# Weight-unit loads issued as one DMA per 128-row chunk, with the high-part copies of the first two units waiting chunk by chunk

A Trainium2 kernel in raw Bass, reviewed for correctness before it was run.

## The reference

~~~python
import jax, jax.numpy as jnp
from jax import lax
import numpy as np
import math
D_MODEL = 2048
BATCH = 1
SEQ = 256
DEPTH = 1
PLE_DIM = 256
ATTN_HEADS = 16
ATTN_KV_HEADS = 4
ATTN_HEAD_DIM = 64
ATTN_GROUP = ATTN_HEADS // ATTN_KV_HEADS
ATTN_Q_WIDTH = ATTN_HEADS * ATTN_HEAD_DIM
ATTN_KV_WIDTH = ATTN_KV_HEADS * ATTN_HEAD_DIM
WINDOW = 128
ATTN_BLOCK = 128
ROPE_THETA = 10000.0
HGRN_WIDTH = D_MODEL // 2
HGRN_EXPAND = 128
HGRN_HEADS = HGRN_WIDTH // HGRN_EXPAND
HGRN_DK = HGRN_EXPAND
HGRN_DV = HGRN_WIDTH // HGRN_HEADS
HGRN_CHUNK = 64
D_FF = ((8 * D_MODEL + 3 * 256 - 1) // (3 * 256)) * 256
RMS_EPS = 1e-6
IN_SIZES = (ATTN_Q_WIDTH, ATTN_KV_WIDTH, ATTN_KV_WIDTH,
            HGRN_HEADS * HGRN_DK, HGRN_HEADS * HGRN_DK, HGRN_HEADS * HGRN_DV, HGRN_HEADS * HGRN_DV,
            D_MODEL, D_MODEL)
IN_WIDTH = sum(IN_SIZES)
def rms_norm(x, gain):
    xf = x.astype(jnp.float32)
    y = xf * lax.rsqrt(jnp.mean(xf * xf, axis=-1, keepdims=True) + RMS_EPS)
    return (y * gain.astype(jnp.float32)).astype(x.dtype)
def rotary(t, positions):
    half = t.shape[-1] // 2
    inv_freq = ROPE_THETA ** (-jnp.arange(half, dtype=jnp.float32) / half)
    ang = positions.astype(jnp.float32)[..., None] * inv_freq
    cos = jnp.cos(ang)[:, :, None, :]
    sin = jnp.sin(ang)[:, :, None, :]
    t1 = t[..., :half].astype(jnp.float32)
    t2 = t[..., half:].astype(jnp.float32)
    return jnp.concatenate([t1 * cos - t2 * sin, t2 * cos + t1 * sin], axis=-1).astype(t.dtype)
def sliding_window_attention(q, k, v, sinks):
    B, S, _, D = q.shape
    nb = S // ATTN_BLOCK
    qb = q.reshape(B, nb, ATTN_BLOCK, ATTN_KV_HEADS, ATTN_GROUP, D)
    def band(t):
        tp = jnp.pad(t, ((0, 0), (ATTN_BLOCK, 0), (0, 0), (0, 0)))
        tb = tp.reshape(B, nb + 1, ATTN_BLOCK, ATTN_KV_HEADS, D)
        return jnp.concatenate([tb[:, :-1], tb[:, 1:]], axis=2)
    kb, vb = band(k), band(v)
    scores = jnp.einsum('bnqhgd,bnkhd->bnhgqk', qb, kb,
                        preferred_element_type=jnp.float32) * (D ** -0.5)
    qi = jnp.arange(ATTN_BLOCK)[:, None] + ATTN_BLOCK
    ki = jnp.arange(2 * ATTN_BLOCK)[None, :]
    local = (ki <= qi) & (qi - ki < WINDOW)
    not_pad = (jnp.arange(nb) > 0)[:, None, None] | (ki >= ATTN_BLOCK)[None]
    valid = local[None] & not_pad
    scores = jnp.where(valid[None, :, None, None], scores, -jnp.inf)
    sink = jnp.broadcast_to(
        sinks.astype(jnp.float32).reshape(1, 1, ATTN_KV_HEADS, ATTN_GROUP, 1, 1),
        scores.shape[:-1] + (1,))
    probs = jax.nn.softmax(jnp.concatenate([scores, sink], axis=-1), axis=-1)[..., :-1]
    out = jnp.einsum('bnhgqk,bnkhd->bnqhgd', probs.astype(v.dtype), vb)
    return out.reshape(B, S, ATTN_HEADS * D)
def hgrn2_recurrence(q, f_logit, i, lb):
    B, S = q.shape[0], q.shape[1]
    nc = S // HGRN_CHUNK
    lb = lb.astype(jnp.float32)
    z = f_logit.astype(jnp.float32)
    log_f = jnp.log(lb + (1.0 - lb) * jax.nn.sigmoid(z))
    k = (1.0 - lb) * jax.nn.sigmoid(-z)
    qf = jax.nn.silu(q.astype(jnp.float32)) * (HGRN_DK ** -0.5)
    vf = i.astype(jnp.float32)
    def to_chunks(t):
        return t.reshape(B, nc, HGRN_CHUNK, HGRN_HEADS, t.shape[-1]).transpose(1, 0, 3, 2, 4)
    qc, kc, vc = to_chunks(qf), to_chunks(k), to_chunks(vf)
    bc = jnp.cumsum(to_chunks(log_f), axis=3)
    causal = jnp.tril(jnp.ones((HGRN_CHUNK, HGRN_CHUNK), dtype=bool))
    def step(state, inp):
        q_c, k_c, v_c, b_c = inp
        b_last = b_c[:, :, -1:, :]
        o_inter = jnp.einsum('bhtk,bhkv->bhtv', q_c * jnp.exp(b_c), state)
        diff = b_c[:, :, :, None, :] - b_c[:, :, None, :, :]
        decay = jnp.exp(jnp.where(causal[:, :, None], diff, -jnp.inf))
        scores = jnp.einsum('bhtk,bhsk,bhtsk->bhts', q_c, k_c, decay)
        o_intra = jnp.einsum('bhts,bhsv->bhtv', scores, v_c)
        new_state = (jnp.exp(b_last[:, :, 0, :])[..., None] * state
                     + jnp.einsum('bhsk,bhsv->bhkv', k_c * jnp.exp(b_last - b_c), v_c))
        return new_state, o_inter + o_intra
    state0 = jnp.zeros((B, HGRN_HEADS, HGRN_DK, HGRN_DV), jnp.float32)
    _, o = lax.scan(step, state0, (qc, kc, vc, bc))
    return o.transpose(1, 0, 3, 2, 4).reshape(B, S, HGRN_HEADS, HGRN_DV).astype(q.dtype)
def first_inputs(seed: int = 0) -> dict:
    key = jax.random.key(seed)
    ks = jax.random.split(key, 20)
    def dense(k, fan_in, fan_out):
        return jax.random.normal(k, (DEPTH, fan_in, fan_out), jnp.float32) * fan_in ** -0.5
    def gain(k, n):
        return 1.0 + 0.02 * jax.random.normal(k, (DEPTH, n), jnp.float32)
    return {
        "x": jax.random.normal(ks[0], (BATCH, SEQ, D_MODEL), jnp.float32),
        "p": jax.random.normal(ks[1], (DEPTH, BATCH, SEQ, PLE_DIM), jnp.float32),
        "positions": jnp.broadcast_to(jnp.arange(SEQ, dtype=jnp.int32), (BATCH, SEQ)),
        "g_mix_pre": gain(ks[2], D_MODEL),
        "w_in": dense(ks[3], D_MODEL, IN_WIDTH),
        "attn_sinks": jax.random.normal(ks[4], (DEPTH, ATTN_HEADS), jnp.float32),
        "hgrn_lb_logits": 0.5 * jax.random.normal(ks[5], (DEPTH + 1, HGRN_HEADS * HGRN_DK), jnp.float32),
        "hgrn_gnorm": gain(ks[6], HGRN_DV),
        "w_attn_branch": dense(ks[7], ATTN_Q_WIDTH, D_MODEL),
        "w_hgrn_branch": dense(ks[8], HGRN_HEADS * HGRN_DV, D_MODEL),
        "w_out": dense(ks[9], D_MODEL, D_MODEL),
        "g_mix_post": gain(ks[10], D_MODEL),
        "g_ffn_pre": gain(ks[11], D_MODEL),
        "w_gate_up": dense(ks[12], D_MODEL, 2 * D_FF),
        "w_down": dense(ks[13], D_FF, D_MODEL),
        "g_ffn_post": gain(ks[14], D_MODEL),
        "g_ple_pre": gain(ks[15], D_MODEL),
        "w_ple_gate": dense(ks[16], D_MODEL, D_MODEL),
        "w_ple_proj": dense(ks[17], PLE_DIM, D_MODEL),
        "g_ple_post": gain(ks[18], D_MODEL),
    }
def first_block(x, p, positions, g_mix_pre, w_in, attn_sinks, hgrn_lb_logits, hgrn_gnorm,
              w_attn_branch, w_hgrn_branch, w_out, g_mix_post, g_ffn_pre, w_gate_up, w_down,
              g_ffn_post, g_ple_pre, w_ple_gate, w_ple_proj, g_ple_post):
    B, S, _ = x.shape
    split_at = np.cumsum(IN_SIZES)[:-1].tolist()
    lb_all = jnp.cumsum(jax.nn.softmax(hgrn_lb_logits.astype(jnp.float32), axis=0), axis=0)
    for layer in range(DEPTH):
        h = rms_norm(x, g_mix_pre[layer])
        proj = h @ w_in[layer]
        aq, ak, av, hq, hf, hi, hg, gate_a, gate_b = jnp.split(proj, split_at, axis=-1)
        aq = rotary(aq.reshape(B, S, ATTN_HEADS, ATTN_HEAD_DIM), positions)
        ak = rotary(ak.reshape(B, S, ATTN_KV_HEADS, ATTN_HEAD_DIM), positions)
        av = av.reshape(B, S, ATTN_KV_HEADS, ATTN_HEAD_DIM)
        y_attn = sliding_window_attention(aq, ak, av, attn_sinks[layer])
        o = hgrn2_recurrence(hq.reshape(B, S, HGRN_HEADS, HGRN_DK),
                             hf.reshape(B, S, HGRN_HEADS, HGRN_DK),
                             hi.reshape(B, S, HGRN_HEADS, HGRN_DV),
                             lb_all[layer].reshape(HGRN_HEADS, HGRN_DK))
        o = rms_norm(o, hgrn_gnorm[layer]) * jax.nn.silu(hg.reshape(B, S, HGRN_HEADS, HGRN_DV))
        y_hgrn = o.reshape(B, S, HGRN_HEADS * HGRN_DV)
        merged = (jax.nn.sigmoid(gate_a) * (y_attn @ w_attn_branch[layer])
                  + jax.nn.sigmoid(gate_b) * (y_hgrn @ w_hgrn_branch[layer]))
        x = x + rms_norm(merged @ w_out[layer], g_mix_post[layer])
        h = rms_norm(x, g_ffn_pre[layer])
        gate, up = jnp.split(h @ w_gate_up[layer], 2, axis=-1)
        x = x + rms_norm((jax.nn.silu(gate) * up) @ w_down[layer], g_ffn_post[layer])
        ple_gate = jax.nn.sigmoid(rms_norm(x, g_ple_pre[layer]) @ w_ple_gate[layer])
        e = (p[layer].astype(x.dtype) @ w_ple_proj[layer]) * ple_gate
        x = x + rms_norm(e, g_ple_post[layer])
    return x
DEPTH_2 = 2
D_FOURIER = D_MODEL // 2
FOURIER_GROUPS = 8
FOURIER_GROUP_DIM = D_FOURIER // FOURIER_GROUPS
V_HEAD_DIM = 128
D_ATTN = D_MODEL // 2
N_HEADS = D_ATTN // V_HEAD_DIM
QK_NOPE_DIM = 128
QK_ROPE_DIM = 64
QK_HEAD_DIM = QK_NOPE_DIM + QK_ROPE_DIM
Q_LORA_RANK = D_MODEL // 4
KV_LORA_RANK = D_MODEL // 8
D_MIX = D_FOURIER + D_ATTN
IN_SPLITS = (D_FOURIER, D_FOURIER, Q_LORA_RANK, KV_LORA_RANK, QK_ROPE_DIM, D_ATTN)
D_IN = sum(IN_SPLITS)
Q_BLOCK = 128
NORM_EPS = 1e-6
DEEPNORM_ALPHA = (2 * DEPTH_2) ** 0.25
DEEPNORM_BETA = (8 * DEPTH_2) ** -0.25
def _layernorm(x, g=None, b=None):
    xf = x.astype(jnp.float32)
    mu = jnp.mean(xf, axis=-1, keepdims=True)
    var = jnp.mean(jnp.square(xf - mu), axis=-1, keepdims=True)
    y = (xf - mu) * lax.rsqrt(var + NORM_EPS)
    if g is not None:
        y = y * g.astype(jnp.float32) + b.astype(jnp.float32)
    return y.astype(x.dtype)
def _rmsnorm(x, g):
    xf = x.astype(jnp.float32)
    y = xf * lax.rsqrt(jnp.mean(jnp.square(xf), axis=-1, keepdims=True) + NORM_EPS)
    return (y * g.astype(jnp.float32)).astype(x.dtype)
def _rope_tables(positions, dtype):
    inv_freq = ROPE_THETA ** (-jnp.arange(0, QK_ROPE_DIM, 2, dtype=jnp.float32) / QK_ROPE_DIM)
    ang = positions.astype(jnp.float32)[..., None] * inv_freq
    return jnp.cos(ang).astype(dtype), jnp.sin(ang).astype(dtype)
def _apply_rope(x, cos, sin):
    x1, x2 = jnp.split(x, 2, axis=-1)
    return jnp.concatenate([x1 * cos - x2 * sin, x2 * cos + x1 * sin], axis=-1)
def _fourier_mix(u, w_fmix):
    B, S, _ = u.shape
    ug = u.reshape(B, S, FOURIER_GROUPS, FOURIER_GROUP_DIM).astype(jnp.float32)
    f = jnp.real(jnp.fft.fftn(ug, axes=(1, 3), norm="ortho")).astype(u.dtype)
    y = jnp.einsum("bsgc,gcd->bsgd", f, w_fmix)
    return y.reshape(B, S, D_FOURIER)
def _mla_attention(q_nope, q_rope, k_nope, k_rope, v):
    B, S, H, _ = q_nope.shape
    nb = S // Q_BLOCK
    scale = 1.0 / math.sqrt(QK_HEAD_DIM)
    qn = q_nope.reshape(B, nb, Q_BLOCK, H, QK_NOPE_DIM).transpose(1, 0, 2, 3, 4)
    qr = q_rope.reshape(B, nb, Q_BLOCK, H, QK_ROPE_DIM).transpose(1, 0, 2, 3, 4)
    def block(args):
        qn_b, qr_b = args
        s = (jnp.einsum("bqhd,bkhd->bhqk", qn_b, k_nope)
             + jnp.einsum("bqhr,bkr->bhqk", qr_b, k_rope)).astype(jnp.float32) * scale
        p = jax.nn.softmax(s, axis=-1).astype(v.dtype)
        return jnp.einsum("bhqk,bkhd->bqhd", p, v)
    o = lax.map(block, (qn, qr))
    return o.transpose(1, 0, 2, 3, 4).reshape(B, S, H * V_HEAD_DIM)
def second_inputs(seed: int = 0) -> dict:
    key = jax.random.key(seed)
    ks = jax.random.split(key, 16)
    f32 = jnp.float32
    x = jax.random.normal(ks[0], (BATCH, SEQ, D_MODEL), f32)
    c = jax.random.normal(ks[1], (BATCH, D_MODEL), f32)
    offs = jax.random.randint(ks[2], (BATCH, 1), 0, SEQ, dtype=jnp.int32)
    positions = (jnp.arange(SEQ, dtype=jnp.int32)[None, :] + offs).astype(jnp.int32)
    w_ada = jax.random.normal(ks[3], (DEPTH_2, D_MODEL, 3 * D_MODEL), f32) * D_MODEL ** -0.5
    b_ada = 0.02 * jax.random.normal(ks[4], (DEPTH_2, 3 * D_MODEL), f32)
    w_in = jax.random.normal(ks[5], (DEPTH_2, D_MODEL, D_IN), f32) * D_MODEL ** -0.5
    q_norm = 1.0 + 0.02 * jax.random.normal(ks[6], (DEPTH_2, Q_LORA_RANK), f32)
    w_q_b = jax.random.normal(ks[7], (DEPTH_2, Q_LORA_RANK, N_HEADS * QK_HEAD_DIM), f32) * Q_LORA_RANK ** -0.5
    kv_norm = 1.0 + 0.02 * jax.random.normal(ks[8], (DEPTH_2, KV_LORA_RANK), f32)
    w_kv_b = jax.random.normal(ks[9], (DEPTH_2, KV_LORA_RANK, N_HEADS * (QK_NOPE_DIM + V_HEAD_DIM)), f32) * KV_LORA_RANK ** -0.5
    w_fmix = jax.random.normal(ks[10], (DEPTH_2, FOURIER_GROUPS, FOURIER_GROUP_DIM, FOURIER_GROUP_DIM), f32) * FOURIER_GROUP_DIM ** -0.5
    w_out = jax.random.normal(ks[11], (DEPTH_2, D_MIX, D_MODEL), f32) * (D_MIX ** -0.5 * DEEPNORM_BETA)
    ln_g = 1.0 + 0.02 * jax.random.normal(ks[12], (DEPTH_2, D_MODEL), f32)
    ln_b = 0.02 * jax.random.normal(ks[13], (DEPTH_2, D_MODEL), f32)
    return {"x": x, "c": c, "positions": positions, "w_ada": w_ada, "b_ada": b_ada,
            "w_in": w_in, "q_norm": q_norm, "w_q_b": w_q_b, "kv_norm": kv_norm,
            "w_kv_b": w_kv_b, "w_fmix": w_fmix, "w_out": w_out, "ln_g": ln_g, "ln_b": ln_b}
def second_block(x, c, positions, w_ada, b_ada, w_in, q_norm, w_q_b, kv_norm, w_kv_b,
              w_fmix, w_out, ln_g, ln_b):
    B, S, D = x.shape
    cos, sin = _rope_tables(positions, x.dtype)
    cos_q, sin_q = cos[:, :, None, :], sin[:, :, None, :]
    c_act = jax.nn.silu(c)
    split_pts = list(np.cumsum(IN_SPLITS)[:-1])
    for l in range(DEPTH_2):
        mod = c_act @ w_ada[l] + b_ada[l]
        shift, scale, gate = jnp.split(mod, 3, axis=-1)
        h = _layernorm(x) * (1.0 + scale[:, None, :]) + shift[:, None, :]
        p = h @ w_in[l]
        u_f, z_f, cq, ckv, k_r, z_a = jnp.split(p, split_pts, axis=-1)
        y_f = _fourier_mix(u_f, w_fmix[l]) * jax.nn.silu(z_f)
        q = (_rmsnorm(cq, q_norm[l]) @ w_q_b[l]).reshape(B, S, N_HEADS, QK_HEAD_DIM)
        q_nope, q_rope = q[..., :QK_NOPE_DIM], _apply_rope(q[..., QK_NOPE_DIM:], cos_q, sin_q)
        kv = (_rmsnorm(ckv, kv_norm[l]) @ w_kv_b[l]).reshape(B, S, N_HEADS, QK_NOPE_DIM + V_HEAD_DIM)
        k_nope, v = kv[..., :QK_NOPE_DIM], kv[..., QK_NOPE_DIM:]
        k_rope = _apply_rope(k_r, cos, sin)
        y_a = _mla_attention(q_nope, q_rope, k_nope, k_rope, v) * jax.nn.silu(z_a)
        y = jnp.concatenate([y_f, y_a], axis=-1) @ w_out[l]
        x = _layernorm(DEEPNORM_ALPHA * x + gate[:, None, :] * y, ln_g[l], ln_b[l])
    return x
def setup_inputs(seed=0):
    out = dict(first_inputs(seed))
    for name, value in second_inputs(seed + 1).items():
        if name != "x":
            out[name + "_2"] = value
    return out
def reference(
    x, p, positions, g_mix_pre, w_in, attn_sinks, hgrn_lb_logits, hgrn_gnorm, w_attn_branch,
    w_hgrn_branch, w_out, g_mix_post, g_ffn_pre, w_gate_up, w_down, g_ffn_post, g_ple_pre,
    w_ple_gate, w_ple_proj, g_ple_post, c_2, positions_2, w_ada_2, b_ada_2, w_in_2, q_norm_2,
    w_q_b_2, kv_norm_2, w_kv_b_2, w_fmix_2, w_out_2, ln_g_2, ln_b_2,
):
    x = first_block(
        x, p, positions, g_mix_pre, w_in, attn_sinks, hgrn_lb_logits, hgrn_gnorm, w_attn_branch,
        w_hgrn_branch, w_out, g_mix_post, g_ffn_pre, w_gate_up, w_down, g_ffn_post, g_ple_pre,
        w_ple_gate, w_ple_proj, g_ple_post,
    )
    return second_block(
        x, c_2, positions_2, w_ada_2, b_ada_2, w_in_2, q_norm_2, w_q_b_2, kv_norm_2, w_kv_b_2,
        w_fmix_2, w_out_2, ln_g_2, ln_b_2,
    )
_drawn_inputs = setup_inputs
def setup_inputs(seed=0):
    import zlib
    import numpy as np
    out = dict(_drawn_inputs(seed))
    spreads = {}
    factors = {'attn_sinks': 3.077,
     'hgrn_gnorm': 3.795,
     'g_mix_post': 3.887,
     'g_ffn_pre': 3.934,
     'g_ffn_post': 5.387,
     'g_ple_pre': 8.0,
     'g_ple_post': 5.672,
     'b_ada_2': 8.0,
     'q_norm_2': 8.0,
     'w_q_b_2': 4.884,
     'kv_norm_2': 8.0}
    for name, (base, spread) in spreads.items():
        noise = np.random.default_rng([zlib.crc32(name.encode()), seed]).standard_normal(out[name].shape)
        drawn = base * np.exp(spread * noise) if base else spread * noise
        out[name] = __import__('jax').numpy.asarray(drawn.astype(out[name].dtype))
    for name, factor in factors.items():
        out[name] = (out[name] * factor).astype(out[name].dtype)
    return out
~~~

## The kernel before

This version passed the check below.

Parts that the change does not touch are left out, as marked.

~~~python
from collections import deque
from contextlib import ExitStack
from dataclasses import dataclass
import numpy as np
import concourse.bass as bass
from concourse import mybir
F32 = mybir.dt.float32
F32R = mybir.dt.float32r
I32 = mybir.dt.int32
ALU = mybir.AluOpType
ACTF = mybir.ActivationFunctionType
AX = mybir.AxisListType
P = 128
D = 2048
DFF = 5632
EPS = 1e-6
MAGIC = 12582912.0
ALPHA = 4.0 ** 0.25
TWO_PI = 2.0 * np.pi
C1 = 6.28125
C2 = float(np.float32(round((TWO_PI - C1) * 2.0 ** 21) / 2.0 ** 21))
C3 = float(TWO_PI - C1 - C2)
PI32 = 3.1415925
LEVELS = (64, 32, 16, 8, 4, 2, 1)
FPARTS = ((0, 4), (4, 8), (8, 11))
SCL = float(192 ** -0.5)
K_ID, K_U, K_AM, K_HM = 0, 128, 384, 768
K_LV = [K_HM + sum(128 // v for v in LEVELS[:n]) for n in range(len(LEVELS) + 1)]
K_IF = K_LV[-1]
K_MH = K_IF + 32
K_SG = K_MH + 4
K_N = K_SG + 2
TOKENS = [*range(128), *range(255, 127, -1)]
# ... lines 34 to 64 left out
class Block:
# ... lines 66 to 69 left out
    nk: int
    n0: int
    nw: int
    ph: str
    pair0: int = 0
# ... lines 75 to 77 left out
    g0: int = 0
    first: int = 0
    half: int = 0
    last: int = 0
    turned: bool = False
def plan():
    b = []
    def add(name, n, w, row0, nk, n0, nw, ph, pair0=0, **k):
        b.append(Block(name, n, w, row0, nk, n0, nw, ph, pair0, **k))
    for n in range(3):
        add("qkv", n, "w_in", 0, 16, 512 * n, 512, "H1")
# ... lines 89 to 129 left out
BLK = plan()
INDEX = {(b.name, b.n): i for i, b in enumerate(BLK)}
SLOTS = []
UNITS = []
for _i, _b in enumerate(BLK):
    _nu = _b.nk // 2
    _b.g0, _b.first = len(UNITS), len(SLOTS)
    UNITS += [(_i, u) for u in range(_nu)]
    _c = _nu - _b.split
# ... lines 139 to 144 left out
NS = len(SLOTS)
def blk(name, n=0):
    return BLK[INDEX[name, n]]
def slot(name, n=0, u=0):
    return blk(name, n).first + u
def done(name, n=0):
    return blk(name, n).last
# ... lines 152 to 154 left out
OP_LENT = {}
LENT = [("Y", -1, None, last_unit("qkv", 2), "Y1"),
# ... lines 157 to 159 left out
def most(t):
    if t < 8:
        return t + 2 + max(0, t - 4) // 2
    for b in BLK:
        if b.name in ("u0", "u1") and b.n == 0 and b.first <= t < b.first + 6:
            return b.g0 + t - b.first + 3
        if b.name in ("u0", "u1", "gate") and b.n == 0 and b.first <= t <= b.last:
            return b.g0 + t - b.first + 4
        if b.name == "wo0" and b.split and b.half < t <= b.last:
            return b.g0 + b.nk // 2 + 1 + (t == b.last)
# ... lines 170 to 174 left out
def splits():
    free = deque((("R", i), None, len(UNITS)) for i in range(4))
    place, at = [], {}
    lent = list(LENT)
    for t in range(-1, NS):
# ... lines 180 to 182 left out
        if t >= 0:
            b, u, ms = SLOTS[t]
            if 1 in ms:
                g = BLK[b].g0 + u
                pl, _, end = place[g]
                free.append((pl, g, end))
        n = 0
        at[t] = []
        while len(place) < min(len(UNITS), most(t)) and (n < 1 + (t % 3 == 0) or len(place) <= SLOTS[max(t, 0)][1] + BLK[SLOTS[max(t, 0)][0]].g0 + 2):
            while free and len(place) > free[0][2]:
                free.popleft()
            if not free:
                break
            at[t].append(len(place))
            place.append(free.popleft())
            n += 1
    assert len(place) == len(UNITS)
    return at, place
SPLIT_AT, PLACE = splits()
HELD = blk("wo0", 3).half + 1, blk("wo0", 3).last
# ... lines 203 to 219 left out
MOD_AFTER = modulation_after()
WINDOWS = [((16, 20, 24, 28), -1, 23, "start"),
# ... lines 222 to 225 left out
class Item:
    unit: int
    mod: int
    place: object
    prev: object
    why: str
ITEMS, ITEM_OF, MOD_ITEM, ITEMS_AT, WINDOW_LAST = [], {}, {}, {}, {}
# ... lines 233 to 261 left out
class Sig:
    def __init__(self, sem):
        self.sem, self.n, self.count, self.sure = sem, 0, {}, False
    def up(self, *key, by=1):
# ... lines 266 to 271 left out
        return self.sem, by
    def dma(self, *key):
        return self.up(*key, by=16)
    def at(self, *key):
# ... lines 276 to 300 left out
AHEAD, START, BEHIND = {}, {}, {}
LEAN = 10
# ... lines 303 to 442 left out
def program(nc, A, out):
    es = ExitStack()
    with es:
        def sb(name, shape, dt=F32):
            return es.enter_context(nc.sbuf_tensor(name, shape, dt))
        CST = sb("cst", [P, K_N])
        COLS = sb("cols", [P, 80])
        BCOL = sb("bcol", [P, 96])
        CCOL = sb("ccol", [P, 128])
        MOD = sb("mod", [P, 96])
        ROPE = sb("rope", [P, 2, 2, 2, 32])
        ST = sb("st", [P, 256])
        RAW = sb("raw", [P, 4, 1024])
        WH = sb("wh", [P, 4, 1024], F32R)
        WL = sb("wl", [P, 4, 1024], F32R)
        HH = sb("hh", [P, 16, 256], F32R)
        HL = sb("hl", [P, 16, 256], F32R)
        AH = sb("ah", [P, 16, 256], F32R)
        AL = sb("al", [P, 16, 256], F32R)
        AR = sb("arena", [P, 88 * 256])
        BANK = [es.enter_context(nc.psum_tensor(f"bank{i}", [P, 512], F32)) for i in range(8)]
        S = Sigs(lambda name: es.enter_context(nc.semaphore(name)))
        OPND = {"H": (HH, HL), "Y": (AH, AL)}
# ... lines 466 to 468 left out
        def two(off, size):
            return kb(off, size).rearrange("p (m n) -> p m n", m=2)
        def raw_at(place):
            kind, i = place
            return RAW[:, i, :] if kind == "raw" else kb(i, 4)
        def landed(place):
            return S.get(f"d_{place[0]}{place[1]}")
        def split_at(g):
            op, i = PLACE[g][0]
# ... lines 478 to 482 left out
        W = {}
# ... lines 484 to 489 left out
        IDN = CST[:, K_ID:K_ID + P]
        MH = CST[:, K_MH:K_MH + 4]
        SS = ST[:, 224:232].rearrange("p (m c) -> p m c", m=2)
        SINK, POS, GN = ST[:, 232:248], ST[:, 248:252], ST[:, 96:224]
        SSUM, RSTD = ST[:, 88:90], ST[:, 90:92]
        R1, NR1 = COLS[:, 76:78], COLS[:, 78:80]
        COL = {"ffn": 16, "ple": 32, "q0": 48, "q1": 52, "kv0": 56, "kv1": 58}
        SUMS = ST[:, 204:220].rearrange("p (m s c) -> p m s c", m=2, s=2)
        MV, VE = ST[:, 192:196].rearrange("p (m s) -> p m s", m=2), ST[:, 196:198]
        LR, NM, LRO = ST[:, 198:200], ST[:, 200:202], ST[:, 202:204]
        SY, SYM, XE, MT = ST[:, 96:112].rearrange("p (k c) -> p k c", k=4), ST[:, 112:116], ST[:, 116:117], ST[:, 118:120]
        SX, SXM, KC = ST[:, 96:112].rearrange("p (k c) -> p k c", k=4), ST[:, 120:124], ST[:, 124:130]
# ... lines 502 to 504 left out
        RS = ST[:, 146:148]
        SQ2, RQ, RK, VQ = ST[:, 156:158], ST[:, 160:162], ST[:, 162:164], ST[:, 164:166]
        X0 = two(72, 16)
        ZERO = kb(58, 1)
        XC = 64 + K_N - K_IF
        XCOL = AR[:, 40 * 256 - XC:40 * 256]
        XT = AR[:, 40 * 256:56 * 256].rearrange("p (k t) -> p k t", k=16)
        LB8, LB1 = kb(13, 1)[:, 0:16].rearrange("p (a c) -> p a c", a=2), kb(13, 1)[:, 16:24]
        RW = kb(14, 2)
        LBR = kb(32, 8).rearrange("p (a n) -> p a n", a=2)
        JUNK = kb(58, 2)
        AQT = kb(56, 8).rearrange("p (b s t) -> p b s t", b=2, s=4)
        AKT = kb(64, 2).rearrange("p (b t) -> p b t", b=2)
        AV, TA, TB, TC = two(66, 2), two(40, 4), two(44, 4), two(68, 4)
        TQ_ = [TA, two(48, 4)]
        TKV, ON = two(52, 4), two(48, 8)
        QT, KT, BT = (kb(o, 8).rearrange("p (b m h t) -> p b m h t", b=2, m=2, h=4) for o in (0, 8, 16))
        V, HG = two(24, 8), two(32, 8)
        GA = two(40, 16)
        GB = [two(o, 4) for o in (56, 60, 0, 4)]
        ADA = [kb(80, 3), kb(83, 3)]
        XR, YR, GR = two(64, 16), two(16, 16), kb(32, 8)
        G_, U_ = [two(0, 4), two(4, 4)], [two(8, 4), two(12, 4)]
        E_, PN = two(40, 16), kb(56, 2).rearrange("p (k t) -> p k t", k=2)
        CS_ = [kb(o, 3)[:, 0:2 * 258].rearrange("p (k n) -> p k n", k=2) for o in (61, 48)]
        CC_ = [kb(o, 1) for o in (60, 52)]
        WF_ = [kb(o, 4).rearrange("p (g n) -> p g n", g=8) for o in (56, 53)]
        AB = kb(80, 8).rearrange("p (m g n) -> p m g n", m=2, g=8)
        TX, TT2 = [two(0, 4), two(4, 4)], [kb(8, 2), kb(10, 2)]
        FY, FZ, CU = two(12, 8), two(29, 8), kb(37, 5)[:, 0:8 * 129].rearrange("p (g n) -> p g n", g=8)
        NB = kb(45, 1)[0:8, 0:129]
        QN = kb(29, 8).rearrange("p (h t) -> p h t", h=8)
        QR = kb(20, 4).rearrange("p (h t) -> p h t", h=4)
        KR = kb(24, 1)
        VN, ZT = two(54, 8), two(80, 4)
        TQ, TRK, TS = two(0, 4), two(4, 4), two(8, 4)
        KN = kb(45, 8).rearrange("p (h t) -> p h t", h=8)
        QV, QA, QB = two(0, 4), two(4, 4), two(8, 4)
        YA = two(37, 8)
        ONE, GBC, PART = kb(9, 1)[:, 0:128], kb(9, 1)[:, 128:160].rearrange("p (k c) -> p k c", k=2), kb(9, 1)[:, 160:166]
        JG, JZ, ZG3 = kb(9, 1)[:, 176:192], kb(60, 2), kb(62, 2)
        JA, JV, W3 = kb(8, 2), kb(10, 2), kb(12, 2)
        PB = [kb(o, 2).rearrange("p (h k) -> p h k", h=2) for o in (25, 27)]
        PT2 = [kb(84, 2), kb(62, 2)]
        GW, LG, LB = kb(0, 8), kb(32, 8), kb(40, 8)
        Z, DG = two(16, 16), kb(8, 1)[0:16, 0:128]
# ... lines 551 to 554 left out
        def att_p(half):
            return kb(76 + 8 * half, 4)
        def att_stat(half, k):
            o = 16 + 20 * half + 4 * k
            return ST[:, o:o + 4]
        def hg_e(b):
            return kb(64 + 4 * b, 4)
        def hg_s(b):
            return kb(72 + 4 * b, 4).rearrange("p (m h t) -> p m h t", m=2, h=4)
        def hg_at(off, m_step, L, l_size):
            return bass.AP(tensor=AR[:, :].tensor, offset=off, ap=[[88 * 256, P], [m_step, 2], [2 * L, 256 // L], [1, l_size]])
        def hg_cut(k, L):
            o = 256 * k
            return hg_at(o, 512 + L, L, L), hg_at(o + L, 512 - L, L, L), hg_at(o + L - 1, 513, L, 1)
        def hg_x(b):
            return kb(80 + 2 * b, 2).rearrange("p (h t) -> p h t", h=4)
        def hg_stat(b, k):
            return ST[:, 56 + 16 * b + 8 * k:56 + 16 * b + 8 * k + 8]
        def mla_stat(z, j, k):
            o = 166 + 12 * z + 6 * (j % 2) + 2 * k
            return ST[:, o:o + 2]
        def pair_of(ph, p):
            hi, lo = OPND[ph[0]]
            return hi[:, 2 * p:2 * p + 2, :], lo[:, 2 * p:2 * p + 2, :]
        BEFORE = {"H2": last_unit("gates", 7), "Y2": last_unit("wh", 3), "H30": last_unit("wo", 3),
                  "H31": last_unit("down", 3), "H32": last_unit("down", 7), "H4": last_unit("down", 7),
                  "Y3": last_unit("up", 10), "Y40": last_unit("pgate", 3), "Y41": last_unit("wo0", 3),
                  "Y50": last_unit("vb0", 1), "Y51": last_unit("vb1", 1)}
        def before(ph, p):
            if (ph, p // 2) in OP_LENT:
                return OP_LENT[ph, p // 2]
            return BEFORE[f"Y4{ph[2]}" if ph[:2] == "Y5" and p < 4 else ph] if ph != "H1" else None
        def drive(eng, main, stages):
            live = []
            for t in range(-1, NS + 40):
                done_early = False
                for name, args in AHEAD.get(t, ()):
                    if name in stages:
                        stages[name](*args)
                    elif name == "unit" and eng in args:
                        main(t)
                        done_early = True
                if t < NS and (eng != "dve" or t < LEAN) and not done_early:
                    main(t)
                for name, args in START.get(t, ()):
                    if name in stages:
                        live.append(stages[name](*args))
                for g in list(live):
                    try:
                        next(g)
                    except StopIteration:
                        live.remove(g)
                if LEAN <= t < NS and eng == "dve" and not done_early:
                    main(t)
                for name, args in BEHIND.get(t, ()):
                    if name in stages:
                        stages[name](*args)
            assert not live
        def sp(e):
            i = e.i
            def item(n):
                it = ITEMS[n]
                dst = raw_at(it.place)
                if it.prev is not None:
                    e.wait_ge(*S.v_item.at(it.prev))
                elif it.why == "hgrn":
                    e.wait_ge(*S.p_op.at("Y1", 7))
                    e.wait_ge(*S.v_hgrn.at(1, "n", 1))
                elif it.why == "merged":
                    e.wait_ge(*S.p_op.at("H2", 7))
                    e.wait_ge(*S.v_add.at(3))
                if it.unit >= 0:
                    b, u = UNITS[it.unit]
                    b = BLK[b]
                    r = b.row0 + 2 * u * P
                    src = W[b.w][r:r + 2 * P, b.n0:b.n0 + b.nw].rearrange("(c p) n -> p c n", p=P)
                    dst = dst[:, 0:2 * b.nw].rearrange("p (c n) -> p c n", c=2)
                else:
                    l, k = divmod(it.mod, 128)
                    src = W[f"w_ada_2@{l}"][16 * k:16 * k + 16, :].rearrange("k (c n) -> (k c) n", c=8)
                    dst = dst[:, 0:768]
                i.dma_start(dst, src).then_inc(*landed(it.place).dma(n))
            def x_t(p):
                a, b = 512 * p if p else -XC, 512 * p + 512
                i.dma_start(AR[:, 40 * 256 + a:40 * 256 + b], A["x_t"][:, XC + a:XC + b]).then_inc(*S.get(f"d_xt{p}").dma())
            def x_nat(c):
                cs = slice(512 * c, 512 * c + 512)
                i.dma_start(X0[:, :, cs], xd[:, :, cs]).then_inc(*S.get(f"d_x{c}").dma())
            item(0)
            x_t(0)
            for n in range(1, 4):
                x_t(n)
                item(n)
            x_t(4)
            item(4)
            for n in range(5, 10):
                if n < 8:
                    x_t(n)
                item(n)
                if n > 7:
                    x_nat(n - 8)
            i.dma_start(CST[:, 0:K_IF], A["k_cst"]).then_inc(*S.d_cst.dma())
            i.dma_start(SINK, A["attn_sinks"].partition_broadcast(P).rearrange("p a n -> p (a n)")).then_inc(*S.d_sink.dma())
            i.dma_start(GN, A["hgrn_gnorm"].partition_broadcast(P).rearrange("p a n -> p (a n)")).then_inc(*S.d_gn.dma())
            for n in range(10, len(ITEMS)):
                item(n)
                if n < 12:
                    x_nat(n - 8)
            for m in range(2):
                for n in (3, 0, 1, 2) if m else range(4):
                    e.wait_ge(*S.v_ln.at(1, m, n))
                    i.dma_start(od[:, m, n * 512:(n + 1) * 512], XR[:, m, n * 512:(n + 1) * 512]).then_inc(*S.d_out.dma(m, n))
            e.wait_ge(*S.d_out.at(1, 2))
        def pool(e):
            i = e.i
            e.wait_ge(*S.a_op.at("H1", 3))
            i.dma_start(CCOL[:, :], A["c_col"]).then_inc(*S.d_ccol.dma())
            i.dma_start(BCOL[:, :], A["b_col"]).then_inc(*S.d_bcol.dma())
            i.dma_start(LB8, A["hgrn_lb_logits"].rearrange("a (p c) -> p a c", c=8)).then_inc(*S.d_lb8.dma())
            def root(o, a, n, sig):
                i.tensor_tensor(o, a, MH[:, 0:n], ALU.pow).then_inc(*sig)
            def row(place, name, l, sig):
                i.dma_start(place, A[name][l:l + 1, :].partition_broadcast(P).rearrange("p a n -> p (a n)")).then_inc(*sig)
            def xstats():
                yield from range(4)
                e.wait_ge(*S.v_rms.at("x"))
                root(RSTD, SSUM, 2, S.g_rms.up("x"))
            def lb():
                yield
                yield
                e.wait_ge(*S.v_lb.at("out"))
                i.dma_start(A["lb_row"].rearrange("a (p c) -> p a c", c=8), LB8).then_inc(*S.d_lbw.dma())
                e.wait_ge(*S.d_lbw.at())
                for a in range(2):
                    i.dma_start(LBR[:, a, :], A["lb_row"][a:a + 1, :].partition_broadcast(P)
                                .rearrange("p a n -> p (a n)")).then_inc(*S.d_lbr.dma(a))
            def hgrn(b):
                e.wait_ge(*S.p_att.at(1, 1, 1, "o"))
                i.memset(hg_s(b), 0.0).then_inc(*S.g_hgrn.up(b, "s"))
                yield from range(8 * 4 + 1 + 4)
                e.wait_ge(*S.v_hgrn.at(b, "ss"))
                ss, r = hg_stat(b, 0), hg_stat(b, 1)
                root(r[:, 0:4], ss[:, 0:4], 4, S.g_hgrn.up(b, "r0"))
                root(r[:, 4:8], ss[:, 4:8], 4, S.g_hgrn.up(b, "r1"))
            def wa(n):
                yield
                cs = slice(n * 512, (n + 1) * 512)
                e.wait_ge(*S.p_op.at("Y1", 7))
                e.wait_ge(*S.p_hgrn.at(1, "o", 1))
                i.dma_start(XR[:, :, cs], xd[:, :, cs]).then_inc(*S.get(f"d_xr{n}").dma())
            def wh(n):
                yield
                if n == 1:
                    e.wait_ge(*S.v_hgrn.at(1, "n", 1))
                    row(GR, "g_mix_post", 0, S.d_row.dma("mix"))
            def close(ph, row_name):
                e.wait_ge(*S.v_rms.at(ph))
# ... lines 712 to 720 left out
            def after(ph, row_name):
                yield
                e.wait_ge(*S.v_res.at(ph, 3))
                row(GR, row_name, 0, S.d_row.dma(ph))
                yield from range(4)
                e.wait_ge(*S.v_rms.at(ph, 2))
                root(RSTD, SSUM, 2, S.g_rms.up(ph, 2))
            def pn():
                e.wait_ge(*S.p_unit.at(last_unit("wo", 3)))
                e.wait_ge(*S.v_res.at("Y2", 3))
                i.dma_start(PN, A["p_t"]).then_inc(*S.d_pn.dma())
                yield
            def prefetch(l):
# ... lines 734 to 738 left out
                else:
                    e.wait_ge(*S.p_mla.at(0, 1, 3, "o"))
                    e.wait_ge(*S.p_mla.at(0, 0, 3, "o"))
                    e.wait_ge(*S.p_op.at("Y50", 7))
                i.dma_start(CC_[l], A["k_cc"]).then_inc(*S.d_mix.dma(l, 0))
                i.dma_start(WF_[l], A["w_fmix_2"][l].rearrange("g c d -> c g d")).then_inc(*S.d_mix.dma(l, 1))
                i.dma_start(CS_[l], A["k_cs"].rearrange("(k p) n -> p k n", p=P)).then_inc(*S.d_mix.dma(l, 2))
                yield
            def pg_a(m):
# ... lines 748 to 752 left out
            def fourier(l):
                yield from range(6)
                e.wait_ge(*S.a_ny.at(l))
                e.wait_ge(*S.a_four.at(l, 3))
                i.dma_start(CU[64:65, 0::2, :], NB[1::2, :]).then_inc(*S.d_ny.dma(l, 0))
                i.dma_start(CU[0:1, 1::2, :], NB[0::2, :]).then_inc(*S.d_ny.dma(l, 1))
            def pre(l):
                e.wait_ge(*S.v_pre.at(l, "ve"))
# ... lines 761 to 769 left out
            def gate_row(l):
                yield
                yield
                e.wait_ge(*S.a_dg.at(l))
                i.dma_start(A["g_row"][l].rearrange("(r c) -> r c", c=P), DG).then_inc(*S.d_grow.dma(l))
                e.wait_ge(*S.d_grow.at(l))
                i.dma_start(GW, A["g_row"][l:l + 1, :].partition_broadcast(P).rearrange("p a n -> p (a n)")).then_inc(*S.d_gw.dma(l))
            def ln_rows(l):
                e.wait_ge(*S.p_op.at(f"Y5{l}", 7))
                e.wait_ge(*S.p_mla.at(l, 1, 3, "o"))
                if l == 0:
                    for k, name in enumerate(("ln_g_2", "ln_b_2")):
                        i.dma_start(GBC[:, k, :], A[name][0:1, :].rearrange("a (p c) -> (a p) c", c=16)).then_inc(*S.d_gb.dma(k))
                for k, name in enumerate(("ln_g_2", "ln_b_2")):
                    i.dma_start(GB2[k:k + 65:32, :], A[name][l, 0:1536].rearrange("(n c) -> n c", n=3)).then_inc(*S.d_gw2.dma(l, k))
                i.memset(WP[:, :, 1:2], 1.0)
                i.memset(WP[:, :, 2:32], 0.0).then_inc(*S.g_wp.up(l))
                row(LG, "ln_g_2", l, S.d_ln.dma(l, "g"))
                row(LB, "ln_b_2", l, S.d_ln.dma(l, "b"))
                yield
            def ln_a(l, m):
# ... lines 791 to 800 left out
        def pe(e):
# ... lines 802 to 833 left out
            def unit(t):
                b, u, ms = SLOTS[t]
                bl = BLK[b]
                g, nw = bl.g0 + u, bl.nw
                acc = BANK[2 * (b % 2)], BANK[2 * (b % 2) + 1]
                if t == bl.first and b >= 2:
                    e.wait_ge(*(S.v_ev if BLK[b - 2].evict == "dve" else S.a_ev).at(b - 2))
                hi, lo = pair_of(bl.ph, bl.pair0 + u)
                wh, wl = split_at(g)
                op, first, last = (bl.ph, bl.pair0 + u), u == 0, u == bl.nk // 2 - 1
                def part(z, q, start=False):
                    for m in range(2):
                        ks, ws = slice(m * P, (m + 1) * P), slice(q * nw, (q + 1) * nw)
                        x = mm(acc[m][:, 0:nw], (lo if z == "x" else hi)[:, q, ks], (wl if z == "w" else wh)[:, ws], start, False)
                    return x
                if g == 0:
# ... lines 850 to 878 left out
                if bl.whole and u == 0:
                    for z in bl.whole:
# ... lines 881 to 887 left out
                        for q in range(2):
                            if z == "h" and q:
                                e.wait_ge(*S.a_op.at(*op))
                            for m in range(2):
                                ks, ws = slice(m * P, (m + 1) * P), slice(q * nw, (q + 1) * nw)
                                x = mm(acc[m][:, 0:nw], (lo if z == "x" else hi)[:, q, ks], (wl if z == "w" else wh)[:, ws],
                                       z == "h" and q == 0, False)
                    x.then_inc(*S.p_unit.up(g))
# ... lines 896 to 898 left out
                if bl.turned:
                    for h in [2 * k + m for m in ms for k in range(2)]:
                        for q in range(2):
                            o, ks = acc[h // 2][:, h % 2 * 256:h % 2 * 256 + 256], slice(q * nw + h * P, q * nw + (h + 1) * P)
                            mm(o, wh[:, ks], hi[:, q, :], first and q == 0, False)
                            mm(o, wl[:, ks], hi[:, q, :], False, False)
                            x = mm(o, wh[:, ks], lo[:, q, :], False, last and q == 1)
# ... lines 906 to 908 left out
                for q in range(2):
                    ws = slice(q * nw, (q + 1) * nw)
                    for m in ms:
                        ks, o = slice(m * P, (m + 1) * P), acc[m][:, 0:nw]
                        mm(o, hi[:, q, ks], wh[:, ws], first and q == 0, False)
                        mm(o, hi[:, q, ks], wl[:, ws], False, False)
                        x = mm(o, lo[:, q, ks], wh[:, ws], False, last and q == 1)
# ... lines 916 to 1002 left out
            def hgrn(b):
# ... lines 1004 to 1045 left out
                O = E.rearrange("p (m n) -> p m n", m=2)
# ... lines 1047 to 1179 left out
                        straight(0)
                        rotated(0)
                        rotated(1)
                        t = straight(1)
                        for w in range(2):
                            t[w].then_inc(*S.p_mla.up(l, w, j, "s"))
                    yield
                    yield
                    yield
                    e.wait_ge(*S.a_mla.at(l, z, j))
                    bk = bank(("mt", l, z, j), S.v_mla, l, z, j, "c")
                    for m in range(2):
                        for k in range(2):
                            t = tr(bk[:, (2 * m + k) * P:(2 * m + k + 1) * P], PB[z][:, m, k * P:(k + 1) * P])
                    t.then_inc(*S.p_mla.up(l, z, j, "t"))
                    yield
                    yield
                    e.wait_ge(*S.v_mla.at(l, z, j, "c"))
                    e.wait_ge(*S.a_ev.at(INDEX[f"vb{l}", j // 2]))
                    bk = bank(("mo", l, z, j), S.v_mla, l, z, j, "o")
                    h = 2 * j + z
                    for m in range(2):
                        for k in range(2):
                            t = mm(bk[:, m * P:(m + 1) * P], pt[:, (2 * m + k) * P:(2 * m + k + 1) * P],
                                   VN[:, k, h * P:(h + 1) * P], k == 0, k == 1)
                    t.then_inc(*S.p_mla.up(l, z, j, "o"))
                    yield
            def ln_k():
                yield
                e.wait_ge(*S.v_lk.at(2))
                bk = bank("lk", S.v_lk, 3)
                mm(bk[:, 0:6], ONE, PART, True, True).then_inc(*S.p_lk.up())
                yield
            def ln_w(l):
                e.wait_ge(*S.v_w.at(l))
                bk = bank(("lw", l), S.a_lw, l)
                e.wait_ge(*S.g_wp.at(l))
                tr(bk[0:96, 0:P], WP.rearrange("p n c -> p (n c)")).then_inc(*S.p_lw.up(l))
                e.wait_ge(*S.d_gw2.at(l, 1))
                e.wait_ge(*S.a_lw.at(l))
                for n in range(l, 3):
                    bk = bank(("lc", l, n), S.v_ln, l, 1, n)
                    rows = slice(32 * n, 32 * n + 2)
                    mm(bk[:, :], WT[rows, :], GB2[rows, :], True, True).then_inc(*S.p_lc.up(l, n))
            def gate_row(l):
                bk = bank(("dg", l), S.a_dg, l)
                e.wait_ge(*S.v_mod.at(l, "s"))
                tr(bk[0:16, 0:P], MOD[:, 48 * l + 32:48 * l + 48]).then_inc(*S.p_dg.up(l))
                yield
            drive("pe", lambda t: unit(t) if t >= 0 else None, dict(
                begin=begin, keep=keep, q=q, kv=kv, att=att, att_t=att_t, hf=hf, hq=hq,
                hgrn=hgrn, wh=wh, mod=mod, res_pair=res_pair, up=up, mix=mix, h_pair=h_pair, h_turn=h_turn, fourier=fourier,
                cq=cq, ckv=ckv, zf=zf, za=za, qr=qr, mla=mla, gate_row=gate_row, ln_k=ln_k, ln_w=ln_w))
        def act(e):
            i = e.i
            def f(o, x, fn, scale=1.0, bias=None, accum=None):
                k = {}
                if bias is not None:
                    k["bias"] = bias
                if accum is not None:
                    k["accum_out"] = accum
                return i.activation(o, x, fn, scale=scale, **k)
            def copy(o, x, scale=1.0):
                return f(o, x, ACTF.Copy, scale=scale)
            def acc(b, m, n=512):
                return BANK[2 * (b % 2) + m][:, 0:n]
            def ended(name, n=0):
                e.wait_ge(*S.p_unit.at(last_unit(name, n)))
                return INDEX[name, n]
            def high(t):
                for n in ITEMS_AT[t]:
                    it = ITEMS[n]
                    if it.unit >= 0:
                        g = it.unit
                        w = 2 * BLK[UNITS[g][0]].nw
                        e.wait_ge(*landed(it.place).at(n))
                        if PLACE[g][1] is not None:
                            e.wait_ge(*S.p_unit.at(PLACE[g][1]))
                        hi, raw = split_at(g)[0], raw_at(it.place)
                        if g < 2:
                            copy(hi[:, 0:512], raw[:, 0:512]).then_inc(*S.a_hik.up(g))
                            if g == 0:
                                x_high(0)
                            copy(hi[:, 512:1024], raw[:, 512:1024]).then_inc(*S.a_hi.up(g))
                        else:
                            copy(hi[:, 0:w], raw[:, 0:w]).then_inc(*S.a_hi.up(g))
            def split(ph, p, scale=None):
                hi = pair_of(ph, p)[0]
                e.wait_ge(*S.p_op.at(ph, p))
                if before(ph, p) is not None:
                    e.wait_ge(*S.p_unit.at(before(ph, p)))
                ps = BANK[bank_of[ph, p]][:, :].rearrange("p (k t) -> p k t", k=2)
                if scale is None:
                    copy(hi, ps).then_inc(*S.a_op.up(ph, p))
                else:
                    x = copy(hi[:, 0, :], ps[:, 0, :], scale=scale[0])
                    if p == 0:
                        x.then_inc(*S.a_tile.up(ph))
                    copy(hi[:, 1, :], ps[:, 1, :], scale=scale[1]).then_inc(*S.a_op.up(ph, p))
            def begin():
                e.wait_ge(*S.v_zero.at())
                copy(ZERO[:, 129:130], ZERO[:, 128:129]).then_inc(*S.a_pre.up())
            def x_split(p):
                if p:
                    x_high(p)
            def x_high(p):
                hi = pair_of("H1", p)[0]
                e.wait_ge(*S.get(f"d_xt{p}").at())
                if p:
                    copy(hi[:, 0, :], XT[:, 2 * p, :], scale=XCOL[:, 2 * p:2 * p + 1])
                copy(hi[:, 1, :], XT[:, 2 * p + 1, :], scale=XCOL[:, 2 * p + 1:2 * p + 2]).then_inc(*S.a_op.up("H1", p))
            def xstats():
                e.wait_ge(*S.a_pre.at())
                e.wait_ge(*S.p_keep.at(0))
                for c in range(4):
                    e.wait_ge(*S.get(f"d_x{c}").at())
                    for m in range(2):
                        x = f(JUNK, X0[:, m, c * 512:(c + 1) * 512], ACTF.Square, accum=SS[:, m, c:c + 1])
                        x.then_inc(*S.a_xs.up(c, m))
                        e.wait_ge(*S.a_xs.at(c, m))
                    yield
            def tables():
                yield
                yield
                for s in range(2):
                    yield
                    for q in range(2):
                        if q:
                            yield
                            yield
                        e.wait_ge(*S.v_tab.at(s, q, 7))
                        f(ROPE[:, s, q, :, :].rearrange("p m n -> p (m n)"), RW[:, 128:192], ACTF.Sin).then_inc(*S.a_tab.up(s, q))
                    yield
            def q(b):
                e.wait_ge(*S.v_r1.at("x"))
                z = ended("qkv", b)
                for m in range(2):
                    x = copy(TQ_[b][:, m, :], acc(z, m), scale=R1[:, m:m + 1])
                x.then_inc(*S.a_ev.up(z))
                yield from range(7)
                for s in range(2):
                    e.wait_ge(*S.p_q.at(b, s))
                    copy(AQT[:, b, 2 * s:2 * s + 2, :].rearrange("p s t -> p (s t)"), BANK[bank_of["q", b, s]][:, :]).then_inc(*S.a_q.up(b, s))
                    yield
            def kv():
                e.wait_ge(*S.v_r1.at("x"))
                z = ended("qkv", 2)
                for m in range(2):
                    copy(TKV[:, m, 0:256], acc(z, m, 256), scale=R1[:, m:m + 1])
                    x = copy(AV[:, m, :], BANK[2 * (z % 2) + m][:, 256:512], scale=R1[:, m:m + 1])
                x.then_inc(*S.a_ev.up(z))
                yield from range(5)
                e.wait_ge(*S.p_k.at())
                copy(AKT.rearrange("p b t -> p (b t)"), BANK[bank_of["k"]][:, :]).then_inc(*S.a_k.up())
            def att(half):
                s, pt = att_s(half), att_p(half)
                for kvb in range(2):
                    for n in range(2):
                        nk, nb = (256, 2) if n else (128, 1)
# ... lines 1339 to 1425 left out
            def hgrn(b):
# ... lines 1427 to 1441 left out
                O = E.rearrange("p (m n) -> p m n", m=2)
# ... lines 1443 to 1790 left out
        def dve(e):
# ... lines 1792 to 1813 left out
            def held(t):
                for n in ITEMS_AT[t]:
                    it = ITEMS[n]
                    raw = raw_at(it.place)
                    if it.unit >= 0:
                        g = it.unit
                        w = 2 * BLK[UNITS[g][0]].nw
                        wh, wl = split_at(g)
                        if g < 2:
# ... lines 1823 to 1831 left out
                    else:
                        l, k = divmod(it.mod, 128)
                        c = CCOL[:, k:k + 1]
                        e.wait_ge(*landed(it.place).at(n))
                        if k == 0:
                            e.wait_ge(*S.a_cond.at())
                            ts(ADA[l], raw[:, 0:768], c, None, ALU.mult).then_inc(*S.v_item.up(n))
                        else:
                            e.wait_ge(*S.v_item.at(MOD_ITEM[it.mod - 1]))
                            stt(ADA[l], raw[:, 0:768], c, ADA[l], ALU.mult, ALU.add).then_inc(*S.v_item.up(n))
            def split(ph, p, scale=None):
# ... lines 1843 to 2595 left out
_INS = ["x", "p", "positions", "g_mix_pre", "w_in", "attn_sinks", "hgrn_lb_logits", "hgrn_gnorm",
# ... lines 2597 to 2600 left out
def kernel(**inputs):
# ... lines 2602 to 2624 left out
    for name, a in data.items():
        arrays[f"in_{name}"] = a
        aps[name] = nc.dram_tensor(f"in_{name}", a.shape, mybir.dt.from_np(a.dtype), kind="ExternalInput").ap()
    aps["lb_row"] = nc.dram_tensor("lb_row", (2, 1024), F32, kind="Internal").ap()
    aps["g_row"] = nc.dram_tensor("g_row", (2, 2048), F32, kind="Internal").ap()
    o = nc.dram_tensor("out_0", (1, 256, 2048), F32, kind="ExternalOutput").ap()
# ... lines 2631 to 2633 left out
~~~

## The change

Each weight unit is 256 rows by `nw` columns and used to arrive in one DMA through a `(c p) n -> p c n` view. The load now goes out as two plain 128-partition DMAs, one per row chunk, into the two halves of the same raw buffer. For the first two units the scalar engine starts the high-part copy of chunk 0 when that chunk's count is reached and waits for chunk 1 only before the second copy. The aim is to start the first matmuls earlier, when nothing else can hide the load.

~~~diff
--- before.py
+++ after.py
@@ -626,10 +626,11 @@
                 if it.unit >= 0:
                     b, u = UNITS[it.unit]
                     b = BLK[b]
                     r = b.row0 + 2 * u * P
-                    src = W[b.w][r:r + 2 * P, b.n0:b.n0 + b.nw].rearrange("(c p) n -> p c n", p=P)
-                    dst = dst[:, 0:2 * b.nw].rearrange("p (c n) -> p c n", c=2)
+                    src = W[b.w]
+                    i.dma_start(dst[:, 0:b.nw], src[r:r + P, b.n0:b.n0 + b.nw]).then_inc(*landed(it.place).dma(n, "first"))
+                    dst, src = dst[:, b.nw:2 * b.nw], src[r + P:r + 2 * P, b.n0:b.n0 + b.nw]
                 else:
                     l, k = divmod(it.mod, 128)
                     src = W[f"w_ada_2@{l}"][16 * k:16 * k + 16, :].rearrange("k (c n) -> (k c) n", c=8)
                     dst = dst[:, 0:768]
@@ -1251,16 +1252,17 @@
                     it = ITEMS[n]
                     if it.unit >= 0:
                         g = it.unit
                         w = 2 * BLK[UNITS[g][0]].nw
-                        e.wait_ge(*landed(it.place).at(n))
+                        e.wait_ge(*(landed(it.place).at(n, "first") if g < 2 else landed(it.place).at(n)))
                         if PLACE[g][1] is not None:
                             e.wait_ge(*S.p_unit.at(PLACE[g][1]))
                         hi, raw = split_at(g)[0], raw_at(it.place)
                         if g < 2:
                             copy(hi[:, 0:512], raw[:, 0:512]).then_inc(*S.a_hik.up(g))
                             if g == 0:
                                 x_high(0)
+                            e.wait_ge(*landed(it.place).at(n))
                             copy(hi[:, 512:1024], raw[:, 512:1024]).then_inc(*S.a_hi.up(g))
                         else:
                             copy(hi[:, 0:w], raw[:, 0:w]).then_inc(*S.a_hi.up(g))
             def split(ph, p, scale=None):
~~~

## The check

The check is the build for the chip, then a run in the instruction-level simulator with its race detector on. The run must end, and the outputs must be finite and agree with the reference within bounds. The ways it can end:

A. it passes
B. a data race: two accesses to the same memory (SBUF, PSUM or DRAM) that nothing orders, a PSUM bank conflict among them
C. a semaphore race: a wait that different increments can meet, or an increment or clear that is not ordered with a wait and can change what the wait sees
D. deadlock or hang: instructions wait on each other for ever, whether the build finds the cycle, the simulator stops, or the run times out
E. NaN or inf turns up in an output or on the way
F. wrong values: finite, but they differ from the reference by more than the check allows
G. a read of memory that was never written or still holds another tile's data, or an access out of bounds
H. the build refuses the kernel: no space, an operand or instruction that the hardware rules do not allow, or a check of the builder such as low-precision accumulation
I. the chip stops the program with an error

## The review, before the run

**Semaphore counts on `landed(place)`.** A unit item used to add 16 and now adds 32: `dma(n, "first")` and then `dma(n)`. Keys `(n, "first")` and `(n,)` differ, and the final increment is registered second. So `at(n)` names the full total, assuming the elided `Sig` body records a running count, as its visible fields suggest. Modulation items still add 16.

**Units with g >= 2.** ACT waits on `landed(it.place).at(n)`, the sum of every increment issued to that place so far. It needs both DMAs in full, so the order in which they finish does not matter. Safe.

**Units 0 and 1, first copy.** This place deserves the least trust. Take unit 0 with its semaphore at 0. `item(0)` issues chunk 0 with +16 and at once chunk 1 with +16, on the same semaphore, with no wait between them. ACT then runs `e.wait_ge(*(landed(it.place).at(n, "first") if g < 2 else ...))`, which is a wait for 16, while up to 32 is in flight.

Nothing says which 16 arrive. The Trainium skill's DMA page explains that each participating SDMA engine posts its own +1. It also says that two in-flight DMAs sharing a semaphore can satisfy the earlier wait with increments from the later one. Both chunks span 128 partitions, so k = 16 for each. Nine engines could finish chunk 0 while seven of them also finish chunk 1: 9 + 7 = 16, with seven engines' share of chunk 0 still outstanding. Issue order on the SP queue is no remedy, because the same page says that completion is not FIFO per issuing engine.

The guarded read is `copy(hi[:, 0:512], raw[:, 0:512])`, exactly the bytes of chunk 0. `S.a_hik` then publishes the result, so its consumers would inherit the weak order. Unit 1 repeats the pattern on its own place. The rest of the startup code gives each separately awaited transfer its own semaphore, as in `d_xt{p}` and `d_x{c}`. Here a partial count is awaited on a shared one. A race detector that treats DMA completions as unordered should report a wait that different increments can meet. The same fault could appear as a data race on `raw`, but the ambiguous wait is the more direct finding. If the simulator completes one queue's DMAs in order, the values come out right.

**Units 0 and 1, second copy.** The added `e.wait_ge(*landed(it.place).at(n))` asks for 32 and needs both DMAs. `a_hi` therefore follows the full landing. Safe.

**Reuse of raw buffers.** `item` still waits `S.v_item.at(it.prev)`, or the `hgrn` or `merged` conditions, before the first of the two DMAs. Both halves come after that wait, so an old tile is not overwritten early. Increments from the previous occupant should have been consumed before the new pair is issued.

**Layout and bounds.** The old view put row `c*128+p` at `dst[p, c*nw:(c+1)*nw]`. The new slices `[:, 0:nw]` from `r:r+P` and `[:, nw:2*nw]` from `r+P:r+2*P` cover the same bytes. Narrow blocks keep the same packing. The two destinations are disjoint, so there is no write conflict between the chunks. Both sides are plain 128-row F32 slices; no cast or new operand form appears.

**Deadlock.** Both increments are always issued before SP can block in a later item, and the final total is reached. The new ACT wait adds no dependence on a later engine step.

**PSUM, numerics, finiteness.** No bank, matmul flag or arithmetic changes. A stale first read at startup could yield unwritten bytes, but only if the simulator lets the wait pass on a mix of increments.

Chances: A 14%, B 8%, C 72%, D 1%, E 1%, F 1%, G 2%, H 1%, I 0%.

Forecast: C.

## The result

The version failed with a semaphore race.

~~~text
SemaphoreRace: Activation (I-2884) waits for semaphore $174 d_raw0 >= 16, which can be met by SP (I-52) (incremented it to 16) and also by SP (I-53) (incremented it to 32): on hardware the wait may pass after either.
~~~

## The repair

A later version passed the same check. Against the failing version:

~~~diff
--- before.py
+++ after.py
@@ -622,19 +622,20 @@
                     e.wait_ge(*S.v_hgrn.at(1, "n", 1))
                 elif it.why == "merged":
                     e.wait_ge(*S.p_op.at("H2", 7))
                     e.wait_ge(*S.v_add.at(3))
                 if it.unit >= 0:
                     b, u = UNITS[it.unit]
                     b = BLK[b]
                     r = b.row0 + 2 * u * P
                     src = W[b.w]
-                    i.dma_start(dst[:, 0:b.nw], src[r:r + P, b.n0:b.n0 + b.nw]).then_inc(*landed(it.place).dma(n, "first"))
+                    i.dma_start(dst[:, 0:b.nw], src[r:r + P, b.n0:b.n0 + b.nw]).then_inc(
+                        *(S.get(f"d_first{it.unit}").dma() if it.unit < 2 else landed(it.place).dma(n, "first")))
                     dst, src = dst[:, b.nw:2 * b.nw], src[r + P:r + 2 * P, b.n0:b.n0 + b.nw]
                 else:
                     l, k = divmod(it.mod, 128)
                     src = W[f"w_ada_2@{l}"][16 * k:16 * k + 16, :].rearrange("k (c n) -> (k c) n", c=8)
                     dst = dst[:, 0:768]
                 i.dma_start(dst, src).then_inc(*landed(it.place).dma(n))
             def x_t(p):
                 a, b = 512 * p if p else -XC, 512 * p + 512
                 i.dma_start(AR[:, 40 * 256 + a:40 * 256 + b], A["x_t"][:, XC + a:XC + b]).then_inc(*S.get(f"d_xt{p}").dma())
@@ -1247,19 +1248,19 @@
             def ended(name, n=0):
                 e.wait_ge(*S.p_unit.at(last_unit(name, n)))
                 return INDEX[name, n]
             def high(t):
                 for n in ITEMS_AT[t]:
                     it = ITEMS[n]
                     if it.unit >= 0:
                         g = it.unit
                         w = 2 * BLK[UNITS[g][0]].nw
-                        e.wait_ge(*(landed(it.place).at(n, "first") if g < 2 else landed(it.place).at(n)))
+                        e.wait_ge(*(S.get(f"d_first{g}").at() if g < 2 else landed(it.place).at(n)))
                         if PLACE[g][1] is not None:
                             e.wait_ge(*S.p_unit.at(PLACE[g][1]))
                         hi, raw = split_at(g)[0], raw_at(it.place)
                         if g < 2:
                             copy(hi[:, 0:512], raw[:, 0:512]).then_inc(*S.a_hik.up(g))
                             if g == 0:
                                 x_high(0)
                             e.wait_ge(*landed(it.place).at(n))
                             copy(hi[:, 512:1024], raw[:, 512:1024]).then_inc(*S.a_hi.up(g))
~~~

## Why

The failing version loads each weight unit with two DMAs that raise one semaphore. In `sp`, the first is `i.dma_start(dst[:, 0:b.nw], src[r:r + P, b.n0:b.n0 + b.nw]).then_inc(*landed(it.place).dma(n, "first"))`. The second, `i.dma_start(dst, src).then_inc(*landed(it.place).dma(n))`, follows with no wait between them. Both increments are 16, because `dma` calls `self.up(*key, by=16)`, and both go to the semaphore of the same place.

In `high`, units 0 and 1 then wait for the lower of the two totals: `e.wait_ge(*(landed(it.place).at(n, "first") if g < 2 else landed(it.place).at(n)))`. On a fresh place the totals are 16 after the first DMA and 32 after the second. The message carries these numbers: Activation (I-2884) waits for `d_raw0 >= 16`, SP (I-52) "incremented it to 16" and SP (I-53) "incremented it to 32".

The semaphore holds a sum and does not record which DMA raised it. Both DMAs can be in flight together, so increments from chunk 1 can bring the sum to 16 before chunk 0 has landed in full. The read behind the wait, `copy(hi[:, 0:512], raw[:, 0:512])`, needs chunk 0. The key `"first"` separates the two DMAs only in the builder's own count, not on the chip.

The other wait on the pair, `e.wait_ge(*landed(it.place).at(n))`, asks for 32. That total needs both DMAs in full, whatever their order. For the same reason ACT's wait for units from 2 on is not ambiguous in this way: it is for the full total.

The repair changes two statements. For `it.unit < 2`, the first DMA now raises `S.get(f"d_first{it.unit}").dma()`, and the matching wait becomes `S.get(f"d_first{g}").at()`. By the code shown, only the chunk 0 DMA of that unit raises this semaphore, so its 16 can mean nothing else.

The place's semaphore now gets 16 from these units, all of it from chunk 1. The unchanged wait before the second copy therefore means that chunk 1 has landed. ACT has by then already waited for chunk 0, so `a_hi` still follows both.

This cures the fault. The ambiguous wait is gone, and the increment it needed has a semaphore of its own. The repaired version passed the same check.

The split into two DMAs stays, so two transfers per unit were not the fault in themselves. The `else` branch that keeps `landed(it.place).dma(n, "first")` for later units leaves their increments as they were, 32 per unit. No wait shown in the repaired version uses that key.

Three things stay open. The message names only `d_raw0`. The other of units 0 and 1 has the same code, but no report for it is shown. Parts of `Sig` and of the code that fills `ITEMS` and `PLACE` are left out, so matching I-52 and I-53 to one particular unit rests on code order and on the value 16. The DVE lines for `g < 2` are left out too, so whether that engine is ordered after chunk 0, now that the place's count covers only chunk 1, is known only from the passing run.

## On a chip

The fault could do harm on a chip: the Trainium skill's "DMA: Bandwidth & Descriptors" says that up to 16 engines each post their own increment, that two in-flight DMAs on one semaphore can fill an earlier wait between them, and that stale partitions were seen on trn2 in one test program for this reason. Here ACT could read partitions of `raw[:, 0:512]` before chunk 0 reached them and pass wrong high parts on through `a_hik`. No run of this kernel on a chip is shown.

## The review in hindsight

The review forecast C and named the place the tool reported. The deciding step was to count the semaphore: "ACT then runs ... which is a wait for 16, while up to 32 is in flight", followed by the question of which 16 arrive. It also rejected issue order on one queue as a remedy, and it separated the sound wait for 32 from the unsound wait for 16.

It noted that other startup transfers have semaphores of their own, as in `d_xt{p}` and `d_x{c}`. The repair gives the first chunk the same treatment.

Its example of nine plus seven engines describes the chip. The tool's message names whole increments, to 16 and to 32. Both lead to the same ambiguous wait. It rested on an assumption about the elided `Sig` body, which it stated, and the totals in the message agree with it. No real flaw stands out.

## What to carry to other kernels

When one DMA is split into two so that a consumer can start on the first part, look for any wait on a partial total of a semaphore that both parts raise. A wait for part of the total can pass before the first part has landed, even when both DMAs come from one queue. For a wait for the full total, check that no later DMA can raise the same semaphore before every DMA counted in that total has landed in full. Give the part that is awaited early a semaphore of its own, then check again what the count on the old semaphore still covers.
